# A change to a kernel

A Trainium2 kernel in Tile for eight cores. Each change is traced through the code before it is run; then its result is given, and at the end why.

## The inputs

From the reference program:

~~~python
D_MODEL = 1024
BATCH = 1
SEQ = 2048
DEPTH = 1
CHUNK = 64
Q_BLOCK = 128
SB_HEADS = 16
SB_HEAD_DIM = 64
SB_WIDTH = SB_HEADS * SB_HEAD_DIM
CV_WIDTH = D_MODEL
CV_KERNEL = 31
LN_EPS = 1e-5
DEEPNORM_ALPHA = (2.0 * DEPTH) ** 0.25
DEEPNORM_BETA = (8.0 * DEPTH) ** -0.25
SPLIT_SIZES = (SB_WIDTH, SB_WIDTH, SB_WIDTH, SB_WIDTH, CV_WIDTH, CV_WIDTH, CV_WIDTH, D_MODEL, D_MODEL)
IN_WIDTH = sum(SPLIT_SIZES)
SPLIT_POINTS = tuple(int(i) for i in np.cumsum(SPLIT_SIZES)[:-1])
kernel_name = "stickbreak_conformer_gated_hybrid"
_first_inputs = setup_float32
_narrow_inputs = setup_float32
_drawn_inputs = setup_float32
def setup_float32(seed: int = 0) -> dict:
    key = jax.random.key(0)
    ks = jax.random.split(key, 14)
    n = lambda kk, shape: jax.random.normal(kk, shape, dtype=jnp.float32)
    x = n(ks[0], (BATCH, SEQ, D_MODEL))
    ln_in_g = 1.0 + 0.02 * n(ks[1], (D_MODEL,))
    ln_in_b = 0.02 * n(ks[2], (D_MODEL,))
    w_in = n(ks[3], (DEPTH, D_MODEL, IN_WIDTH)) * D_MODEL ** -0.5
    w_sb_proj = n(ks[4], (DEPTH, SB_WIDTH, D_MODEL)) * (SB_WIDTH ** -0.5) * DEEPNORM_BETA
    conv_w = n(ks[5], (DEPTH, CV_KERNEL, CV_WIDTH)) * CV_KERNEL ** -0.5
    conv_b = 0.02 * n(ks[6], (DEPTH, CV_WIDTH))
    conv_ln_g = 1.0 + 0.02 * n(ks[7], (DEPTH, CV_WIDTH))
    conv_ln_b = 0.02 * n(ks[8], (DEPTH, CV_WIDTH))
    w_cv_proj = n(ks[9], (DEPTH, CV_WIDTH, D_MODEL)) * (CV_WIDTH ** -0.5) * DEEPNORM_BETA
    w_out = n(ks[10], (DEPTH, D_MODEL, D_MODEL)) * (D_MODEL ** -0.5) * DEEPNORM_BETA
    ln_post_g = 1.0 + 0.02 * n(ks[11], (DEPTH, D_MODEL))
    ln_post_b = 0.02 * n(ks[12], (DEPTH, D_MODEL))
    return {"x": x, "ln_in_g": ln_in_g, "ln_in_b": ln_in_b, "w_in": w_in,
            "w_sb_proj": w_sb_proj, "conv_w": conv_w, "conv_b": conv_b,
            "conv_ln_g": conv_ln_g, "conv_ln_b": conv_ln_b, "w_cv_proj": w_cv_proj,
            "w_out": w_out, "ln_post_g": ln_post_g, "ln_post_b": ln_post_b}
def setup_float32(seed=0):
    import zlib
    import numpy as np
    out = dict(_first_inputs(seed))
    spreads = {}
    factors = {'ln_in_b': 2.759,
     'conv_b': 8.0,
     'conv_ln_g': 8.0,
     'conv_ln_b': 8.0,
     'ln_post_g': 2.829,
     'ln_post_b': 2.887}
    for name, (base, spread) in spreads.items():
        noise = np.random.default_rng([zlib.crc32(name.encode()), seed]).standard_normal(out[name].shape)
        drawn = base * np.exp(spread * noise) if base else spread * noise
        out[name] = __import__('jax').numpy.asarray(drawn.astype(out[name].dtype))
    for name, factor in factors.items():
        out[name] = (out[name] * factor).astype(out[name].dtype)
    return out
def setup_float32(seed=0):
    out = dict(_narrow_inputs(seed))
    wider = {'conv_ln_g': 6.74, 'conv_ln_b': 7.01, 'ln_post_g': 3.18, 'ln_post_b': 3.18}
    for name, times in wider.items():
        mean = out[name].mean()
        out[name] = (mean + times * (out[name] - mean)).astype(out[name].dtype)
    return out
def setup_float32(seed=0):
    import zlib
    import numpy as np
    out = dict(_drawn_inputs(seed))
    spreads = {}
    factors = {}
    for name, (base, spread) in spreads.items():
        noise = np.random.default_rng([zlib.crc32(name.encode()), seed]).standard_normal(out[name].shape)
        drawn = base * np.exp(spread * noise) if base else spread * noise
        out[name] = __import__('jax').numpy.asarray(drawn.astype(out[name].dtype))
    for name, factor in factors.items():
        out[name] = (out[name] * factor).astype(out[name].dtype)
    return out
def setup_inputs():
    return {k: jnp.asarray(v).astype(jnp.bfloat16) for k, v in setup_float32(0).items()}
~~~

## The kernel

This version passes the check below.

~~~python
import concourse.bass as bass
import concourse.tile as tile
from concourse import mybir
from concourse.libnrt import ArmIdentity, PhysicalAddress, get_dma_mask_from_physical
from concourse.masks import make_identity
F32 = mybir.dt.float32
BF16 = mybir.dt.bfloat16
F16 = mybir.dt.float16
I32 = mybir.dt.int32
ACT = mybir.ActivationFunctionType
ALU = mybir.AluOpType
GROUPS = [list(range(8))]
EPS = 1e-5
ALPHA = 2.0 ** 0.25
BIG = float(2 ** 31)
CHIP_PHYS = 8
def rank0_of(arm):
    first = int(arm) - int(arm) % CHIP_PHYS
    (p,) = [p for p in range(first, first + CHIP_PHYS) if ArmIdentity(p, n=128).logical % 8 == 0]
    return p
def input_shard_spec():
    return {}
def kernel(tc, ins, outs):
    nc = tc.nc
    x = ins["x"][0]
    w_in = ins["w_in"][0]
    out = outs[0]
    out = out[0] if len(out.shape) == 3 else out
    pid = nc.sync.partition_id()
    gpid = nc.gpsimd.partition_id()
    apid = nc.scalar.partition_id()
    def ksplit(w):
        return w.rearrange("(ko ki) n -> ki ko n", ki=128)
    w_in_k = ksplit(w_in)
    with (
        tc.tile_pool(name="const", bufs=1) as cp,
        tc.tile_pool(name="persist", bufs=1) as pp,
        tc.tile_pool(name="xload", bufs=2) as xp,
        tc.tile_pool(name="small", bufs=4) as sp,
        tc.tile_pool(name="att", bufs=2) as ap,
        tc.tile_pool(name="row", bufs=1) as rp,
        tc.tile_pool(name="psA", bufs=2, space=bass.MemoryType.PSUM) as psA,
        tc.tile_pool(name="psL", bufs=2, space=bass.MemoryType.PSUM) as psL,
        tc.tile_pool(name="psX", bufs=1, space=bass.MemoryType.PSUM) as psX,
        tc.tile_pool(name="psO", bufs=1, space=bass.MemoryType.PSUM) as psO,
    ):
        nc.scalar.preload_act_table_set("natural_log_exp_and_others")
        vec_raw = cp.tile([32, 128], BF16, name="vec_raw")
        xq = []
        wslice = {}
        def load_slice(i, nm, after=None):
            w = pp.tile([128, 8, 128], BF16, name="w" + nm)
            if after is not None:
                after(w[0:1, 0, 0:1])
            nc.sync.dma_start(out=w[:], in_=w_in_k[:, :, bass.ds(i * 1024 + pid * 128, 128)])
            wslice[nm] = w
        def load_x(c, t):
            nc.sync.dma_start(out=t[:], in_=x[512 * c:512 * (c + 1), :].rearrange("(i p) d -> p i d", p=128))
        for c in range(4):
            t = xp.tile([128, 4, 1024], BF16, name="xq")
            if c == 0:
                for i in range(4):
                    nc.sync.dma_start(out=t[:, i, :], in_=x[128 * i:128 * (i + 1), :])
                    if i == 0:
                        for j, nm in enumerate(["ln_in_g", "ln_in_b", "conv_ln_g", "conv_ln_b"]):
                            nc.scalar.dma_start(out=vec_raw[8 * j:8 * (j + 1), :],
                                                in_=ins[nm][:].flatten().rearrange("(ko ki) -> ko ki", ki=128))
                for i, nm in enumerate(["q", "k", "v", "z"]):
                    load_slice(i, nm)
            elif c == 1:
                load_x(1, t)
            xq.append(t)
            if c == 0:
                xs = xp.tile([128, 2, 1024], BF16, name="xs", bufs=1)
                for hf in range(2):
                    nc.scalar.dma_start(out=xs[:, hf, :], in_=x[bass.ds(hf * 1024 + apid * 128, 128), :])
        xo1 = xp.tile([128, 1, 1024], BF16, name="xo1", bufs=1)
        wfull = {}
        def load_full(nm, src, after=None):
            w = pp.tile([128, 8, 1024], BF16, name="wf" + nm, tag="wf", bufs=2)
            if after is not None:
                after(w[0:1, 0, 0:1])
            nc.sync.dma_start(out=w[:], in_=src)
            wfull[nm] = w
        ident = cp.tile([128, 128], BF16, name="ident")
        make_identity(nc, ident[:])
        negU = cp.tile([128, 128], F16, name="negU")
        nc.gpsimd.memset(negU[:], -1.0)
        nc.gpsimd.affine_select(out=negU[:], in_=negU[:], pattern=[[-1, 128]], base=0,
                                channel_multiplier=1, compare_op=ALU.is_ge, fill=0.0)
        negO = cp.tile([128, 128], F16, name="negO")
        nc.gpsimd.memset(negO[:], -1.0)
        mask = cp.tile([128, 2, 512], BF16, name="mask")
        nc.gpsimd.memset(mask[:], BIG)
        for e in range(2):
            nc.gpsimd.affine_select(out=mask[:, e, 0:256], in_=mask[:, e, 0:256], pattern=[[1, 256]],
                                    base=-1 - e, channel_multiplier=-2, compare_op=ALU.is_ge, fill=0.0)
        zero = cp.tile([128, 512], BF16, name="zero")
        nc.vector.memset(zero[:], 0.0)
        def warm(n):
            ps = psL.tile([128, 2, 512], F32, name="L")
            for _ in range(n):
                nc.tensor.matmul(ps[:, 0, :], zero[:, 0:128], zero[:], start=True, stop=True)
        warm(24)
        ones = cp.tile([128, 128], BF16, name="ones")
        nc.gpsimd.memset(ones[:], 1.0 / 1024.0)
        epsc = cp.tile([128, 1], F32, name="epsc")
        nc.vector.memset(epsc[:], EPS)
        vec_ps = psA.tile([128, 512], BF16, name="pA")
        nc.tensor.transpose(vec_ps[:, 0:32], vec_raw[:], ident[0:32, 0:32])
        vecs = cp.tile([128, 32], F32, name="vecs")
        nc.vector.tensor_copy(vecs[:], vec_ps[:, 0:32])
        lin_g, lin_b, cln_g, cln_b = [vecs[:, 8 * i:8 * (i + 1)] for i in range(4)]
        state = {}
        def conv_taps():
            cw_raw = cp.tile([31, 128], BF16, name="cw_raw")
            nc.gpsimd.dma_start(out=cw_raw[:], in_=ins["conv_w"][0][:, bass.ds(gpid * 128, 128)])
            cb_raw = cp.tile([128, 1], BF16, name="cb_raw")
            nc.gpsimd.dma_start(out=cb_raw[:], in_=ins["conv_b"][:].flatten()[bass.ds(gpid * 128, 128)].rearrange("(p o) -> p o", o=1))
            cb = cp.tile([128, 1], F32, name="cb")
            nc.gpsimd.tensor_copy(cb[:], cb_raw[:])
            cw_rep = ap.tile([31, 4, 4, 32], BF16, name="cw_rep", tag="sgo")
            nc.gpsimd.tensor_copy(cw_rep[:].rearrange("k g j c -> k j g c"),
                                  cw_raw[:].rearrange("k (o g c) -> k o g c", o=1, c=32).to_broadcast([31, 4, 4, 32]))
            cz_ps = psA.tile([128, 512], BF16, name="pA")
            for g in range(4):
                nc.tensor.transpose(cz_ps[:, 32 * g:32 * g + 31], cw_rep[:, g, :, :].rearrange("k j c -> k (j c)"), ident[0:31, 0:31])
            cz = cp.tile([128, 4, 36], BF16, name="cz")
            nc.gpsimd.memset(cz[:], 0.0)
            for j in range(4):
                nc.vector.tensor_copy(cz[32 * j:32 * (j + 1), :, 5 - j:36 - j],
                                      cz_ps[32 * j:32 * (j + 1), 0:128].rearrange("p (g k) -> p g k", k=32)[:, :, 0:31])
            i32 = cp.tile([128, 32], BF16, name="i32")
            nc.gpsimd.tensor_tensor(out=i32[:], in0=ident[:, 0:32], in1=ident[:, 32:64], op=ALU.add)
            nc.gpsimd.tensor_tensor(out=i32[:], in0=i32[:], in1=ident[:, 64:96], op=ALU.add)
            nc.gpsimd.tensor_tensor(out=i32[:], in0=i32[:], in1=ident[:, 96:128], op=ALU.add)
            Wc = pp.tile([128, 144, 32], BF16, name="Wc", tag="diag")
            nc.gpsimd.tensor_tensor(out=Wc[:], in0=i32[:].rearrange("p (o c) -> p o c", o=1).to_broadcast([128, 144, 32]),
                                    in1=cz[:].rearrange("p g a -> p (g a)").rearrange("p (a o) -> p a o", o=1).to_broadcast([128, 144, 32]),
                                    op=ALU.mult)
            state["Wc"], state["cb"] = Wc, cb
        rowvecs = {}
        post2 = {}
        res2 = rp.tile([128, 2, 512], BF16, name="res2")
        cmat = cp.tile([128, 2, 64], F32, name="cmat")
        for j in range(2):
            nc.vector.tensor_tensor(out=cmat[:, j, :], in0=ident[:, 0:64], in1=ident[:, 64:128], op=ALU.add)
        nc.vector.tensor_scalar(out=cmat[:], in0=cmat[:], scalar1=0.5, scalar2=None, op0=ALU.mult)
        def load_rest():
            def after(dst):
                nc.vector.tensor_copy(dst, st_all[0:1, 0, 0, 0:1])
            def rowvec(nm):
                t = rp.tile([128, 1024], BF16, name=nm + "_r", tag="grow", bufs=2)
                after(t[0:1, 0:1])
                nc.sync.dma_start(out=t[:], in_=ins[nm][:].flatten().rearrange("(o d) -> o d", o=1).to_broadcast([128, 1024]))
                rowvecs[nm] = t
            after(xq[2][0:1, 0, 0:1])
            load_x(2, xq[2])
            load_slice(5, "cg", after)
            load_slice(4, "cv", after)
            after(xo1[0:1, 0, 0:1])
            nc.vector.tensor_copy(xo1[64:65, 0, 0:1], st_all[64:65, 0, 0, 0:1])
            for i in range(2):
                nc.sync.dma_start(out=xo1[64 * i:64 * (i + 1), 0, :], in_=x[bass.ds(1024 + 512 * i + pid * 64, 64), :])
            rowvec("ln_in_g")
            rowvec("ln_in_b")
            load_full("zcv", w_in_k[:, :, 6144:7168], after)
            load_x(3, xq[3])
            load_full("gsb", w_in_k[:, :, 7168:8192], after)
        def load_rest2():
            load_full("gcv", w_in_k[:, :, 8192:9216])
            load_full("cvp", ksplit(ins["w_cv_proj"][0]))
            load_full("o", ksplit(ins["w_out"][0]))
            for nm in ["ln_post_g", "ln_post_b"]:
                t = rp.tile([128, 1024], BF16, name=nm + "_r", tag="grow", bufs=2)
                nc.sync.dma_start(out=t[:], in_=ins[nm][:].flatten().rearrange("(o d) -> o d", o=1).to_broadcast([128, 1024]))
                rowvecs[nm] = t
                t = rp.tile([128, 512], BF16, name=nm + "_2")
                for j in range(2):
                    nc.sync.dma_start(out=t[64 * j:64 * (j + 1), :],
                                      in_=ins[nm][:].flatten().rearrange("(o d) -> o d", o=1)[:, 512 * j:512 * (j + 1)].to_broadcast([64, 512]))
                post2[nm] = t
        def act(out, in_, func, **kw):
            return nc.scalar.activation(out=out, in_=in_, func=func, **kw)
        def rsqrt(out, var):
            act(out, var, ACT.Ln, bias=epsc[0:var.shape[0], :])
            act(out, out, ACT.Exp, scale=-0.5)
        later = []
        def flush():
            todo = list(later)
            later.clear()
            for f in todo:
                f()
        def sigmoid(out, in_, then=None):
            e = ap.tile([128, 512], BF16, name="sg")
            act(e[:], in_, ACT.Exp, scale=-1.0)
            nc.vector.tensor_scalar(out=e[:], in0=e[:], scalar1=float(2 ** 60), scalar2=None, op0=ALU.min)
            def rest():
                l = e[:].bitcast(F16)
                act(l, e[:], ACT.Ln, bias=1.0)
                act(out, l, ACT.Exp, scale=-1.0)
                if then is not None:
                    then()
            later.append(rest)
        def order_after(inst, prev):
            if prev is not None:
                tc.add_manual_dep(inst.ins, prev.ins.name,
                                  mybir.DependencyInfo(mybir.DependencyClass.NoSync, mybir.DependencyReason.DATA),
                                  reason="one open group per bank")
        def ln_stats(src, a, n, mv):
            for i in range(n):
                st = sp.tile([128, 2, 6], F32, name="st")
                for j in range(2):
                    nc.vector.bn_stats(out=st[:, j, :], in_=src[:, a + i, 512 * j:512 * (j + 1)])
                nc.vector.bn_aggr(out=mv[:, i, :], in_=st[:])
        def ln_apply(dst, src, mean, rstd):
            return nc.vector.tensor_scalar(out=dst, in0=src, scalar1=mean, scalar2=rstd, op0=ALU.subtract, op1=ALU.mult)
        def transpose_tiles(srcs, dst, off, ks, engines, banks=None):
            n = len(srcs)
            per = 4 // n
            for k0 in range(ks.start, ks.stop, per):
                if banks and k0 in banks:
                    ps = banks[k0]
                else:
                    ps = psA.tile([128, 512], BF16, name="pA")
                for a in range(per):
                    for i in range(n):
                        nc.tensor.transpose(ps[:, 128 * (n * a + i):128 * (n * a + i + 1)], srcs[i][:, 128 * (k0 + a):128 * (k0 + a + 1)], ident[:])
                for a in range(per):
                    k = k0 + a
                    src = ps[:, 128 * n * a:128 * n * (a + 1)]
                    if engines[k % len(engines)] == "v":
                        nc.vector.tensor_scalar(out=dst[:, k, off:off + 128 * n], in0=src, scalar1=lin_g[:, k:k + 1],
                                                scalar2=lin_b[:, k:k + 1], op0=ALU.mult, op1=ALU.add)
                    else:
                        act(dst[:, k, off:off + 128 * n], src, ACT.Identity, scale=lin_g[:, k:k + 1], bias=lin_b[:, k:k + 1])
        def proj(w, rhs):
            ps = psA.tile([128, 512], F32, name="pA")
            for k in range(8):
                nc.tensor.matmul(ps[:], w[:, k, :], rhs(k), start=(k == 0), stop=(k == 7))
            return ps
        def proj_groups(lhs, rhs, n, wid):
            ps = psA.tile([128, 512], F32, name="pA")
            prev = None
            for i in range(n):
                for k in range(8):
                    m = nc.tensor.matmul(ps[:, wid * i:wid * (i + 1)], lhs(i, k), rhs(i, k), start=(k == 0), stop=(k == 7))
                    if k == 0:
                        order_after(m, prev)
                prev = m
            return ps
        xT = pp.tile([128, 8, 2048], BF16, name="xT", tag="xT")
        xoT = pp.tile([128, 8, 256], BF16, name="xoT")
        qT = pp.tile([128, 2048], BF16, name="qT")
        kT = [pp.tile([128, 2048], BF16, name="kT%d" % h) for h in range(2)]
        nc.gpsimd.memset(kT[0][64:128, :], 0.0)
        nc.gpsimd.memset(kT[1][0:64, :], 0.0)
        vE = pp.tile([128, 8, 2, 128], BF16, name="vE")
        zs = pp.tile([128, 16, 128], BF16, name="zs")
        u4 = pp.tile([128, 4, 520], BF16, name="u4", tag="uT")
        nc.gpsimd.memset(u4[:, :, 0:8], 0.0)
        def silu(out, ps, copy):
            sg = ap.tile([128, 512], BF16, name="sgo")
            sigmoid(sg[:], ps[:], lambda: nc.gpsimd.tensor_tensor(out=out, in0=out, in1=sg[:], op=ALU.mult))
            copy(out, ps[:])
        def in_q(c):
            ps = proj(wslice["q"], lambda k: xT[:, k, 512 * c:512 * (c + 1)])
            nc.scalar.copy(qT[:, 512 * c:512 * (c + 1)], ps[:])
        def in_k(c):
            ps = proj(wslice["k"], lambda k: xT[:, k, 512 * c:512 * (c + 1)])
            for h, copy in enumerate([nc.scalar.copy, nc.vector.tensor_copy]):
                copy(kT[h][64 * h:64 * (h + 1), 512 * c:512 * (c + 1)], ps[64 * h:64 * (h + 1), :])
        def in_v(c):
            t0 = 512 * c
            ps = proj_groups(lambda i, k: xT[:, k, t0 + 256 * (i // 2) + i % 2:t0 + 256 * (i // 2) + 256:2],
                             lambda i, k: wslice["v"][:, k, :], 4, 128)
            nc.scalar.copy(vE[:, 2 * c:2 * c + 2, :, :].rearrange("p a b n -> p (a b n)"), ps[:])
        def in_z(c):
            t0 = 512 * c
            ps = proj_groups(lambda i, k: xT[:, k, t0 + 128 * i:t0 + 128 * (i + 1)], lambda i, k: wslice["z"][:, k, :], 4, 128)
            silu(zs[:, 4 * c:4 * c + 4, :].rearrange("p a n -> p (a n)"), ps, nc.scalar.copy)
        mv_own = cp.tile([128, 3, 2], F32, name="mv_own")
        st_own = cp.tile([128, 2, 2], F32, name="st_own")
        st_all = cp.tile([128, 8, 2, 2], F32, name="st_all")
        rs1 = cp.tile([128, 1], F32, name="rs1")
        def stats_own():
            for i in range(2):
                ln_stats(xs, i, 1, mv_own[:, i:i + 1, :])
            nc.vector.tensor_copy(st_own[:, :, 0], mv_own[:, 0:2, 0])
            rsqrt(st_own[:, :, 1], mv_own[:, 0:2, 1])
        def stats_exchange():
            flat = st_all[:].rearrange("p r a b -> p r (a b)")
            with tc.collective(replica_groups=GROUPS, shared_outs=[flat], sems=1) as cc:
                (recv,) = cc.sems
                inc = cc.remote_dma_broadcast_einops(flat, st_own[:].rearrange("p a b -> p (a b)"), remote_sem=recv, repeat="R p f -> S p R f")
                cc.wait_inc(recv, inc, acquire=[flat])
        mv0 = cp.tile([128, 4, 2], F32, name="mv0")
        rs0 = cp.tile([128, 4], F32, name="rs0")
        def in_ln0(a):
            ln_stats(xq[0], a, 2, mv0[:, a:a + 2, :])
            rsqrt(rs0[:, a:a + 2], mv0[:, a:a + 2, 1])
            if a == 0:
                nm = cp.tile([128, 2], F32, name="nm0")
                nc.vector.scalar_tensor_tensor(out=nm[:], in0=mv0[:, 0:2, 0], scalar=-1.0, in1=rs0[:, 0:2], op0=ALU.mult, op1=ALU.mult)
                for i in range(2):
                    act(xq[0][:, i, :], xq[0][:, i, :], ACT.Identity, scale=rs0[:, i:i + 1], bias=nm[:, i:i + 1])
                return
            for i in range(a, a + 2):
                ln_apply(xq[0][:, i, :], xq[0][:, i, :], mv0[:, i, 0:1], rs0[:, i:i + 1])
        def in_ln(c, a):
            for i in range(a, a + 2):
                t = 4 * c + i
                state["ln"] = ln_apply(xq[c][:, i, :], xq[c][:, i, :], st_all[:, t % 8, t // 8, 0:1], st_all[:, t % 8, t // 8, 1:2])
        def in_tr0():
            banks = [psA.tile([128, 512], BF16, name="pA")[:] for _ in range(2)]
            for i in range(2):
                t = psL.tile([128, 2, 512], F32, name="L")
                banks += [t[:, j, :].bitcast(BF16)[:, 0:512] for j in range(2)]
            banks.append(psX.tile([128, 512], F32, name="X")[:].bitcast(BF16)[:, 0:512])
            banks.append(psO.tile([128, 4, 128], F32, name="O")[:].rearrange("p a n -> p (a n)").bitcast(BF16)[:, 0:512])
            for i in range(4):
                for k in range(8):
                    nc.tensor.transpose(banks[k][:, 128 * i:128 * (i + 1)], xq[0][:, i, 128 * k:128 * (k + 1)], ident[:])
            for k in range(8):
                if k % 2:
                    nc.vector.tensor_scalar(out=xT[:, k, 0:512], in0=banks[k], scalar1=lin_g[:, k:k + 1], scalar2=lin_b[:, k:k + 1],
                                            op0=ALU.mult, op1=ALU.add)
                else:
                    act(xT[:, k, 0:512], banks[k], ACT.Identity, scale=lin_g[:, k:k + 1], bias=lin_b[:, k:k + 1])
        def in_tr(c, k):
            transpose_tiles([xq[c][:, i, :] for i in range(4)], xT, 512 * c, range(k, k + 2), "av")
        def proj_phases(w, g):
            ps = psA.tile([128, 512], F32, name="pA")
            for k in range(8):
                for j in range(4):
                    nc.tensor.matmul(ps[32 * j:32 * (j + 1), :], w[:, k, 32 * g:32 * (g + 1)], xT[:, k, j::4],
                                     start=(k == 0), stop=(k == 7))
            return ps
        def in_cg(g):
            ps = proj_phases(wslice["cg"], g)
            sg = ap.tile([128, 512], BF16, name="sgo")
            sigmoid(sg[:], ps[:])
            state["sg%d" % g] = sg
        def in_cv(g):
            ps = proj_phases(wslice["cv"], g)
            nc.vector.tensor_tensor(out=u4[:, g, 8:520], in0=ps[:], in1=state["sg%d" % g][:], op=ALU.mult)
        res = rp.tile([128, 2, 1024], BF16, name="res")
        def rows_stats():
            ln_stats(xo1, 0, 1, mv_own[:, 2:3, :])
            later.append(lambda: (rsqrt(rs1[:], mv_own[:, 2:3, 1]), later.append(rows_apply)))
        def rows_apply():
            ln_apply(xs[:, 0, :], xs[:, 0, :], st_own[:, 0, 0:1], st_own[:, 0, 1:2])
            ln_apply(xo1[:, 0, :], xo1[:, 0, :], mv_own[:, 2, 0:1], rs1[:])
        def rows_in(k):
            src = [xs[:, 0, :], xo1[:, 0, :]]
            transpose_tiles(src, xoT, 0, range(k, k + 4), "av")
            hf = k // 4
            nc.gpsimd.tensor_tensor(out=res[:, hf, :], in0=src[hf], in1=rowvecs["ln_in_g"][:], op=ALU.mult)
            nc.gpsimd.tensor_tensor(out=res[:, hf, :], in0=res[:, hf, :], in1=rowvecs["ln_in_b"][:], op=ALU.add)
        def rows_split():
            for i in range(2):
                for j in range(2):
                    nc.sync.dma_start(out=res2[64 * j:64 * (j + 1), i, :], in_=res[64 * i:64 * (i + 1), 1, 512 * j:512 * (j + 1)])
        gg = xp.tile([128, 2, 8, 256], BF16, name="gg", tag="xq")
        yt = xp.tile([128, 1024], F32, name="yt", tag="xq")
        gates = {"zcv": rp.tile([128, 8, 256], BF16, name="gzcv"), "gsb": gg[:, 0], "gcv": gg[:, 1]}
        def gate(nm, o):
            w = wfull[nm]
            ps = proj_groups(lambda i, k: w[:, k, 128 * (o + i):128 * (o + i + 1)], lambda i, k: xoT[:, k, :], 2, 256)
            gv = gates[nm][:, o:o + 2, :].rearrange("p a n -> p (a n)")
            if nm == "zcv":
                if o == 0:
                    conv["ez"] = xp.tile([128, 8, 256], BF16, name="ez", tag="xs", bufs=1)
                ez = conv["ez"][:, o:o + 2, :].rearrange("p a n -> p (a n)")
                nc.vector.tensor_copy(gv, ps[:])
                act(ez, ps[:], ACT.Exp, scale=-1.0)
                nc.vector.tensor_scalar(out=ez, in0=ez, scalar1=BIG, scalar2=1.0, op0=ALU.min, op1=ALU.add)
            else:
                sigmoid(gv, ps[:])
        ustage = pp.tile([128, 8, 256], BF16, name="ustage")
        conv = {}
        def conv_phase(p):
            Wc, cb = state["Wc"], state["cb"]
            ps = psA.tile([128, 512], F32, name="pA")
            for m in range(9):
                for g in range(4):
                    nc.tensor.matmul(ps[32 * g:32 * (g + 1), :], Wc[:, 36 * g + 4 * m + 3 - p, :], u4[:, g, m:m + 512],
                                     start=(m == 0), stop=(m == 8))
            for col, off, wid in ((0, 0, 32), (256, 128, 16), (384, 192, 16)):
                nc.vector.tensor_scalar(out=ustage[:, :, off + p:off + 4 * wid:4],
                                        in0=ps[:, col:col + 8 * wid].rearrange("p (r i) -> p r i", r=8),
                                        scalar1=cb[:], scalar2=None, op0=ALU.add)
        def conv_exchange():
            uall = pp.tile([128, 8, 256], BF16, name="uall", tag="uT")
            conv["uall"] = uall
            with tc.collective(replica_groups=GROUPS, shared_outs=[uall[:]], sems=1) as cc:
                (recv,) = cc.sems
                inc = cc.remote_dma_broadcast_einops(uall[:], ustage[:], remote_sem=recv, rearrange="R P S F -> S P R F")
                cc.wait_inc(recv, inc, acquire=[uall[:]])
        def load_late():
            late = pp.tile([128, 2, 8, 1024], BF16, name="late", tag="xT")
            conv["oall"] = late[:, 0]
            wfull["sbp"] = late[:, 1]
            for r in range(8):
                later.append(lambda r=r: nc.gpsimd.memset(late[:, 0, r, :], 0.0))
            nc.sync.dma_start(out=wfull["sbp"], in_=ksplit(ins["w_sb_proj"][0]))
        def bcn(t, n):
            return t.rearrange("p (o n) -> p o n", o=1).to_broadcast([128, n, 256])
        def conv_ln_mean():
            uall = conv["uall"]
            mu_ps = psA.tile([128, 512], F32, name="pA")
            for k in range(8):
                nc.tensor.matmul(mu_ps[:, 0:256], ones[:], uall[:, k, :], start=(k == 0), stop=(k == 7))
            mu = rp.tile([128, 256], F32, name="mu")
            nc.vector.tensor_copy(mu[:], mu_ps[:, 0:256])
            udq = pp.tile([128, 2, 8, 256], BF16, name="udq", tag="diag")
            conv["ud"], conv["usq"], conv["mu"] = udq[:, 0, :, :], udq[:, 1, :, :], mu
        def conv_ln_sq(a):
            ud, usq = conv["ud"][:, a:a + 4, :], conv["usq"][:, a:a + 4, :]
            nc.vector.tensor_tensor(out=ud, in0=conv["uall"][:, a:a + 4, :], in1=bcn(conv["mu"][:], 4), op=ALU.subtract)
            nc.vector.tensor_tensor(out=usq, in0=ud, in1=ud, op=ALU.mult)
        def conv_ln_var():
            ud, usq = conv["ud"], conv["usq"]
            var_ps = psA.tile([128, 512], F32, name="pA")
            for k in range(8):
                nc.tensor.matmul(var_ps[:, 0:256], ones[:], usq[:, k, :], start=(k == 0), stop=(k == 7))
            cvar = rp.tile([128, 256], F32, name="cvar")
            rstd16 = rp.tile([128, 256], BF16, name="crstd16")
            act(cvar[:], var_ps[:, 0:256], ACT.Ln, bias=epsc[:])
            act(rstd16[:], cvar[:], ACT.Exp, scale=-0.5)
            conv["rstd"] = rstd16
        def conv_gate():
            conv["cT"] = pp.tile([128, 8, 256], BF16, name="cT", tag="ustage")
        def conv_gate1(a):
            d, h = conv["ud"][:, a:a + 4, :], conv["usq"][:, a:a + 4, :]
            nc.vector.tensor_tensor(out=d, in0=d, in1=bcn(conv["rstd"][:], 4), op=ALU.mult)
            for k in range(4):
                nc.vector.tensor_scalar(out=h[:, k, :], in0=d[:, k, :], scalar1=cln_g[:, a + k:a + k + 1], scalar2=cln_b[:, a + k:a + k + 1],
                                        op0=ALU.mult, op1=ALU.add)
            act(d, h, ACT.Exp, scale=-1.0)
            z = gates["zcv"][:, a:a + 4, :]
            nc.gpsimd.tensor_tensor(out=z, in0=h, in1=z, op=ALU.mult)
            def middle():
                nc.vector.tensor_scalar(out=d, in0=d, scalar1=BIG, scalar2=1.0, op0=ALU.min, op1=ALU.add)
                nc.vector.tensor_tensor(out=d, in0=d, in1=conv["ez"][:, a:a + 4, :], op=ALU.mult)
                later.append(rest)
            def rest():
                l = d.bitcast(F16)
                act(l, d, ACT.Ln)
                act(d, l, ACT.Exp, scale=-1.0)
                nc.vector.tensor_tensor(out=conv["cT"][:, a:a + 4, :], in0=z, in1=d, op=ALU.mult)
            later.append(middle)
        def conv_proj(hf, o):
            if o == 0 and hf == 0:
                conv["mcv"] = rp.tile([128, 8, 256], BF16, name="mcv", tag="gzcv")
            cT, mcv = conv["cT"], conv["mcv"]
            w = wfull["cvp"]
            cols = slice(128 * hf, 128 * (hf + 1))
            ps = proj_groups(lambda i, k: w[:, k, 128 * (o + i):128 * (o + i + 1)], lambda i, k: cT[:, k, cols], 4, 128)
            nc.vector.tensor_tensor(out=mcv[:, o:o + 4, cols], in0=ps[:].rearrange("p (a n) -> p a n", n=128),
                                    in1=gates["gcv"][:, o:o + 4, cols], op=ALU.mult)
        PIECES = [(0, 128, 0, 0, 0), (1024, 64, 128, 0, 1), (1536, 64, 192, 64, 1)]
        astage = [rp.tile([128, 8, PIECES[i][1]], BF16, name="astage%d" % i) for i in range(3)]
        piece = [{}, {}, {}]
        def exchange_a(i):
            np_ = PIECES[i][1]
            aall = rp.tile([128, 8, np_], BF16, name="aall%d" % i)
            piece[i]["aall"] = aall
            with tc.collective(replica_groups=GROUPS, shared_outs=[aall[:]], sems=1) as cc:
                (recv,) = cc.sems
                inc = cc.remote_dma_broadcast_einops(aall[:], astage[i][:], remote_sem=recv, rearrange="R P S F -> S P R F")
                cc.wait_inc(recv, inc, acquire=[aall[:]])
            if i == 2:
                for nm in ["mg", "y", "yn"]:
                    piece[i][nm] = piece[1][nm]
            else:
                piece[i]["mg"] = rp.tile([128, 8, 128], BF16, name="mg")
                piece[i]["y"] = yt
                piece[i]["yn"] = rp.tile([128, 1024], BF16, name="yn")
            piece[i]["st"] = sp.tile([128, 2, 6], F32, name="stf")
        def merge(i, o, n):
            _, wid, gc, p0, _ = PIECES[i]
            aall, mg = piece[i]["aall"], piece[i]["mg"]
            w = wfull["sbp"]
            ps = proj_groups(lambda j, k: w[:, k, 128 * (o + j):128 * (o + j + 1)], lambda j, k: aall[:, k, :], n, wid)
            t = ap.tile([128, n, wid], F32, name="mt", bufs=1)
            nc.vector.tensor_tensor(out=t[:], in0=ps[:, 0:n * wid].rearrange("p (a n) -> p a n", n=wid),
                                    in1=gates["gsb"][:, o:o + n, gc:gc + wid], op=ALU.mult)
            nc.vector.tensor_tensor(out=mg[:, o:o + n, p0:p0 + wid], in0=t[:], in1=conv["mcv"][:, o:o + n, gc:gc + wid], op=ALU.add)
        def out_proj(i, j):
            _, wid, _, p0, hf = PIECES[i]
            mg, y, st = piece[i]["mg"], piece[i]["y"], piece[i]["st"]
            ps = psA.tile([128, 512], F32, name="pA")
            rows = slice(p0, p0 + wid)
            for k in range(8):
                nc.tensor.matmul(ps[rows, :], mg[:, k, rows], wfull["o"][:, k, 512 * j:512 * (j + 1)], start=(k == 0), stop=(k == 7))
            nc.vector.scalar_tensor_tensor(out=y[rows, 512 * j:512 * (j + 1)], in0=res[rows, hf, 512 * j:512 * (j + 1)], scalar=ALPHA,
                                           in1=ps[rows, :], op0=ALU.mult, op1=ALU.add)
            nc.vector.bn_stats(out=st[rows, j, :], in_=y[rows, 512 * j:512 * (j + 1)])
        def out_proj2(i):
            _, wid, _, p0, _ = PIECES[i]
            mg = piece[i]["mg"]
            ps = psA.tile([128, 512], F32, name="pA")
            for k in range(8):
                for j in range(2):
                    nc.tensor.matmul(ps[64 * j:64 * (j + 1), :], mg[:, k, p0:p0 + 64], wfull["o"][:, k, 512 * j:512 * (j + 1)],
                                     start=(k == 0), stop=(k == 7))
            y = yt[:, 512 * (i - 1):512 * i]
            nc.vector.scalar_tensor_tensor(out=y, in0=res2[:, i - 1, :], scalar=ALPHA, in1=ps[:], op0=ALU.mult, op1=ALU.add)
            st = sp.tile([128, 6], F32, name="st2")
            nc.vector.bn_stats(out=st[:], in_=y)
            mv = sp.tile([128, 2], F32, name="mv2")
            nc.vector.bn_aggr(out=mv[:], in_=st[:])
            nc.vector.scalar_tensor_tensor(out=mv[:, 1:2], in0=mv[:, 0:1], scalar=mv[:, 0:1], in1=mv[:, 1:2], op0=ALU.mult, op1=ALU.add)
            mps = psA.tile([128, 512], F32, name="pA")
            nc.tensor.matmul(mps[:, 0:2], cmat[:].rearrange("p a b -> p (a b)"), mv[:], start=True, stop=True)
            mt = sp.tile([128, 4], F32, name="mt2")
            nc.vector.tensor_copy(mt[:, 0:2], mps[:, 0:2])
            nc.vector.scalar_tensor_tensor(out=mt[:, 2:3], in0=mt[:, 0:1], scalar=mt[:, 0:1], in1=mt[:, 1:2], op0=ALU.mult, op1=ALU.subtract)
            act(mt[:, 3:4], mt[:, 2:3], ACT.Ln, scale=-1.0, bias=epsc[:])
            act(mt[:, 3:4], mt[:, 3:4], ACT.Exp, scale=-0.5)
            piece[i]["mt"] = mt
        def gather0(oall, yn):
            with tc.collective(replica_groups=GROUPS, shared_outs=[oall], sems=1, alternate_barrier_sems=True) as cc:
                (recv,) = cc.sems
                for arm in tc.SwitchCoreId([mybir.EngineType.Pool], n=128):
                    rank = arm.logical % 8
                    dst = rank0_of(arm)
                    to = PhysicalAddress.from_phys(dst)
                    cc.remote_dma(oall[:, rank, :], yn, remote_sem=recv, pid=to.pnc, routing_id=to.rid,
                                  dma_engine_mask=get_dma_mask_from_physical(int(arm), dst))
                    if rank == 0:
                        first = int(arm) - int(arm) % CHIP_PHYS
                        inc = sum(get_dma_mask_from_physical(p, dst).bit_count() for p in range(first, first + CHIP_PHYS))
                        cc.wait_inc(recv, inc, acquire=[oall])
        def finish2(i):
            row0, wid, _, _, _ = PIECES[i]
            cl = slice(512 * (i - 1), 512 * i)
            y, yn, mt = yt[:, cl], piece[i]["yn"][:, cl], piece[i]["mt"]
            nc.vector.tensor_scalar(out=yn, in0=y, scalar1=mt[:, 0:1], scalar2=mt[:, 3:4], op0=ALU.subtract, op1=ALU.mult)
            nc.vector.tensor_tensor(out=yn, in0=yn, in1=post2["ln_post_g"][:], op=ALU.mult)
            nc.vector.tensor_tensor(out=yn, in0=yn, in1=post2["ln_post_b"][:], op=ALU.add)
            if i == 1:
                oall = pp.tile([128, 8, 512], BF16, name="oall1", tag="diag")
                nc.gpsimd.memset(oall[:], 0.0)
                oall = oall[:]
            else:
                oall = conv["oall"][:, :, cl]
            gather0(oall, yn)
            dst = out[row0:row0 + 512, :].rearrange("(r p) d -> p r d", p=64)
            for j, eng in enumerate([nc.sync, nc.scalar]):
                eng.dma_start(out=dst[:, :, 512 * j:512 * (j + 1)], in_=oall[64 * j:64 * (j + 1)])
        def finish(i):
            row0, wid, _, p0, hf = PIECES[i]
            rows = slice(p0, p0 + wid)
            y, st, yn = piece[i]["y"], piece[i]["st"], piece[i]["yn"]
            mv = sp.tile([128, 2], F32, name="mvf")
            nc.vector.bn_aggr(out=mv[rows, :], in_=st[rows])
            r = sp.tile([128, 1], F32, name="rf")
            act(r[rows, :], mv[rows, 1:2], ACT.Ln, bias=epsc[rows, :])
            act(r[rows, :], r[rows, :], ACT.Exp, scale=-0.5)
            oall = conv["oall"][rows, :, :]
            nc.vector.tensor_scalar(out=yn[:], in0=y[:], scalar1=mv[:, 0:1], scalar2=r[:], op0=ALU.subtract, op1=ALU.mult)
            nc.vector.tensor_tensor(out=yn[:], in0=yn[:], in1=rowvecs["ln_post_g"][:], op=ALU.mult)
            nc.vector.tensor_tensor(out=yn[:], in0=yn[:], in1=rowvecs["ln_post_b"][:], op=ALU.add)
            gather0(oall, yn[:])
            nc.sync.dma_start(out=out[row0:row0 + 8 * wid, :].rearrange("(r p) d -> p r d", p=wid), in_=oall)
        Sacc, Oacc = {}, {}
        def stage_qk(u):
            c, b, h = u["c"], u["b"], u["h"]
            lo, n, t0 = u["lo"], u["n"], 512 * u["c"]
            L = psL.tile([128, 2, 512], F32, name="L")
            for e in range(2):
                nc.tensor.matmul(L[:, e, 0:n], kT[h][:, 256 * b + e:256 * b + 256:2], qT[:, t0 + lo:t0 + 512], start=True, stop=True)
            u["L"] = L
        def stage_e(u):
            c, b, n, L = u["c"], u["b"], u["n"], u["L"]
            E = ap.tile([128, 2, 512], BF16, name="E", bufs=4)
            act(E[:, :, 0:n], L[:, :, 0:n], ACT.Exp, scale=0.125)
            if b >= 2 * c:
                clamp = nc.vector.tensor_tensor(out=E[:, :, 0:n], in0=E[:, :, 0:n], in1=mask[:, :, 0:n], op=ALU.min)
            else:
                clamp = nc.vector.tensor_scalar(out=E[:, :, 0:n], in0=E[:, :, 0:n], scalar1=BIG, scalar2=None, op0=ALU.min)
            order_after(clamp, state.get("ln"))
            nc.vector.scalar_tensor_tensor(out=E[:, 1, 0:n], in0=E[:, 0, 0:n], scalar=1.0, in1=E[:, 1, 0:n], op0=ALU.add, op1=ALU.mult)
            q = ap.tile([128, 512], BF16, name="q")
            nc.vector.tensor_tensor(out=q[:, 0:n], in0=E[:, 0, 0:n], in1=E[:, 1, 0:n], op=ALU.add)
            u["E"], u["q"] = E, q
        def stage_ln(u):
            n = u["n"]
            lp = ap.tile([128, 512], F16, name="lp", bufs=3)
            act(lp[:, 0:n], u["q"][:, 0:n], ACT.Ln, bias=1.0)
            u["lp"] = lp
        def stage1(u):
            c, b, h = u["c"], u["b"], u["h"]
            n, E, lp = u["n"], u["E"], u["lp"]
            S = Sacc.get(h)
            X = psX.tile([128, 512], F32, name="X")
            nc.tensor.matmul(X[:, 0:n], negU[:], lp[:, 0:n], start=True, stop=(b == 2 * c + 1))
            if b == 2 * c:
                nc.tensor.matmul(X[:, 256:512], negO[:], S[:, 256:512], start=False, stop=True)
            elif b < 2 * c:
                nc.tensor.matmul(X[:, 0:n], negO[:], S[:, 0:n], start=False, stop=True)
            C = ap.tile([128, 512], BF16, name="C")
            act(C[:, 0:n], X[:, 0:n], ACT.Exp)
            W = ap.tile([128, 2, 512], BF16, name="W")
            nc.vector.tensor_tensor(out=W[:, :, 0:n], in0=E[:, :, 0:n],
                                    in1=C[:, 0:n].rearrange("p (o n) -> p o n", o=1).to_broadcast([128, 2, n]), op=ALU.mult)
            u["W"] = W
            if b > 0:
                Sn = ap.tile([128, 512], F16, name="S%d" % h)
                if b == 2 * c + 1:
                    nc.gpsimd.tensor_copy(Sn[:, 256:512], lp[:, 0:256])
                elif b == 2 * c:
                    nc.gpsimd.tensor_copy(Sn[:, 0:256], lp[:, 0:256])
                    nc.gpsimd.tensor_tensor(out=Sn[:, 256:512], in0=lp[:, 256:512], in1=S[:, 256:512], op=ALU.add)
                else:
                    nc.gpsimd.tensor_tensor(out=Sn[:], in0=lp[:], in1=S[:], op=ALU.add)
                Sacc[h] = Sn
        def stage2(u):
            c, b, h, lo, W = u["c"], u["b"], u["h"], u["lo"], u["W"]
            if u["first"]:
                O = psO.tile([128, 4, 128], F32, name="O")
                nc.tensor.matmul(O[:].rearrange("p a n -> p (a n)"), zero[:, 0:128], zero[:], start=True, stop=False, skip_group_check=True)
                Oacc[c] = O
            O = Oacc[c]
            for s in range(lo // 128, 4):
                for e in range(2):
                    nc.tensor.matmul(O[:, s, 64 * h:64 * (h + 1)], W[:, e, 128 * s - lo:128 * (s + 1) - lo],
                                     vE[:, b, e, 64 * h:64 * (h + 1)], start=False,
                                     stop=(b == 0 and e == 1), skip_group_check=True)
            if not u["last"]:
                return
            a = ap.tile([128, 4, 128], BF16, name="a", bufs=1)
            nc.vector.tensor_tensor(out=a[:], in0=O[:], in1=zs[:, 4 * c:4 * c + 4, :], op=ALU.mult)
            ps = psA.tile([128, 512], BF16, name="pA")
            for s in range(4):
                nc.tensor.transpose(ps[:, 128 * s:128 * (s + 1)], a[:, s, :], ident[:])
            if c < 2:
                dst = astage[0][:, 4 * c:4 * c + 4, :]
            else:
                dst = astage[c - 1][:]
            nc.scalar.copy(dst.rearrange("p a n -> p (a n)"), ps[:])
            if c > 0:
                exchange_a(c - 1)
        units = []
        for c in range(4):
            for b in range(2 * c + 1, -1, -1):
                for h in range(2):
                    lo = 256 if b == 2 * c + 1 else 0
                    units.append(dict(c=c, b=b, h=h, lo=lo, n=512 - lo, first=(b == 2 * c + 1 and h == 0), last=(b == 0 and h == 1)))
        P = lambda f, *a: (lambda: f(*a))
        def stage_in(c):
            return [P(in_tr, c, k) for k in range(0, 8, 2)] + [P(in_q, c), P(in_k, c), P(in_v, c), P(in_z, c)]
        fills = [
            [P(in_v, 0), P(in_z, 0)] + stage_in(1) + [conv_taps, rows_stats, load_rest2],
            [P(in_ln, 2, 0), P(in_ln, 2, 2)] + stage_in(2) + [P(in_ln, 3, 0), P(in_ln, 3, 2)] + stage_in(3) + [P(rows_in, 0), P(rows_in, 4), rows_split],
            [f for g in range(4) for f in (P(in_cg, g), P(gate, "zcv", 2 * g), P(in_cv, g))] +
            [P(conv_phase, 0), P(gate, "gsb", 0), P(conv_phase, 1), P(gate, "gsb", 2), P(conv_phase, 2), P(conv_phase, 3), conv_exchange,
             P(gate, "gsb", 4), P(gate, "gsb", 6)],
            [load_late, P(gate, "gcv", 0), conv_ln_mean, P(conv_ln_sq, 0), P(gate, "gcv", 2), P(conv_ln_sq, 4), P(gate, "gcv", 4), conv_ln_var,
             conv_gate, P(conv_gate1, 0), P(gate, "gcv", 6), P(conv_gate1, 4), lambda: None, lambda: None] +
            [P(conv_proj, 0, 0), P(conv_proj, 0, 4)] +
            [P(merge, 0, 0, 4), P(merge, 0, 4, 4), P(out_proj, 0, 0), P(out_proj, 0, 1), P(finish, 0)] +
            [P(conv_proj, 1, 0), P(conv_proj, 1, 4), P(merge, 1, 0, 8)],
        ]
        in_ln0(0)
        in_ln0(2)
        in_tr0()
        in_q(0)
        in_k(0)
        stats_own()
        stats_exchange()
        in_ln(1, 0)
        in_ln(1, 2)
        load_rest()
        def at(i, f):
            if 0 <= i < len(units):
                f(units[i])
        def step(pos, fl):
            at(pos + 1, stage_qk)
            at(pos, stage_e)
            flush()
            at(pos - 1, stage_ln)
            for f in fl:
                f()
            at(pos - 2, stage1)
            at(pos - 3, stage2)
        stage_qk(units[0])
        pos = 0
        for c in range(4):
            nu = len([u for u in units if u["c"] == c])
            fl = fills[c]
            for i in range(nu):
                step(pos, fl[i * len(fl) // nu:(i + 1) * len(fl) // nu])
                pos += 1
        step(pos, [])
        step(pos + 1, [])
        step(pos + 2, [])
        flush()
        out_proj2(1)
        finish2(1)
        merge(2, 0, 4)
        merge(2, 4, 4)
        out_proj2(2)
        finish2(2)
~~~

## The check

Each version is built for the chip and then run in the instruction-level simulator with its race detector on. The run must end, and the outputs must be finite and agree with the reference within bounds. A version can fail by a data race, a semaphore race, a deadlock, NaN or inf, wrong values, a read of memory that it has not written, or a refusal by the build. The simulator fills memory that was never written with NaN and refuses most reads of bytes that still belong to an earlier tile. Tile gives a tile its slot at its first write; tiles of one tag take their slots in the order in which the code first writes them, while other ready work may be reordered; a deadlock over slots is found when the kernel is built. The race detector takes semaphore waits and drains, with what follows from them, as order. Queue order serves between TensorE's matmuls and transposes, except in the row-tile case below; on another engine it does not order a compute instruction's write after an earlier compute instruction's read, whatever the distance. It also counts as data races, when nothing orders them, two engines on one PSUM bank and 32-partition quadrant, reads included; two matmuls from different row tiles of one tiling mode into one bank and quadrant; and two Pool instructions in which different Q7 cores both read or both write the same 16 partitions, the cores being counted from each operand's start partition. A wait on an engine's compute instruction covers its earlier compute instructions. Most reads of SBUF or PSUM bytes last written under another tensor's name are refused, padding included.

## Change 1, to the kernel above

~~~diff
--- before.py
+++ after.py
@@ -168,9 +168,6 @@
             load_x(3, xq[3])
             load_full("gsb", w_in_k[:, :, 7168:8192], after)
         def load_rest2():
-            load_full("gcv", w_in_k[:, :, 8192:9216])
-            load_full("cvp", ksplit(ins["w_cv_proj"][0]))
-            load_full("o", ksplit(ins["w_out"][0]))
             for nm in ["ln_post_g", "ln_post_b"]:
                 t = rp.tile([128, 1024], BF16, name=nm + "_r", tag="grow", bufs=2)
                 nc.sync.dma_start(out=t[:], in_=ins[nm][:].flatten().rearrange("(o d) -> o d", o=1).to_broadcast([128, 1024]))
@@ -512,6 +509,9 @@
             mv = sp.tile([128, 2], F32, name="mv2")
             nc.vector.bn_aggr(out=mv[:], in_=st[:])
             nc.vector.scalar_tensor_tensor(out=mv[:, 1:2], in0=mv[:, 0:1], scalar=mv[:, 0:1], in1=mv[:, 1:2], op0=ALU.mult, op1=ALU.add)
+            piece[i]["mv"] = mv
+        def out_stats2(i):
+            mv = piece[i]["mv"]
             mps = psA.tile([128, 512], F32, name="pA")
             nc.tensor.matmul(mps[:, 0:2], cmat[:].rearrange("p a b -> p (a b)"), mv[:], start=True, stop=True)
             mt = sp.tile([128, 4], F32, name="mt2")
@@ -650,16 +650,18 @@
                     lo = 256 if b == 2 * c + 1 else 0
                     units.append(dict(c=c, b=b, h=h, lo=lo, n=512 - lo, first=(b == 2 * c + 1 and h == 0), last=(b == 0 and h == 1)))
         P = lambda f, *a: (lambda: f(*a))
+        load_gcv = P(load_full, "gcv", w_in_k[:, :, 8192:9216])
+        load_cvp = P(load_full, "cvp", ksplit(ins["w_cv_proj"][0]))
+        load_o = P(load_full, "o", ksplit(ins["w_out"][0]))
         def stage_in(c):
             return [P(in_tr, c, k) for k in range(0, 8, 2)] + [P(in_q, c), P(in_k, c), P(in_v, c), P(in_z, c)]
         fills = [
             [P(in_v, 0), P(in_z, 0)] + stage_in(1) + [conv_taps, rows_stats, load_rest2],
             [P(in_ln, 2, 0), P(in_ln, 2, 2)] + stage_in(2) + [P(in_ln, 3, 0), P(in_ln, 3, 2)] + stage_in(3) + [P(rows_in, 0), P(rows_in, 4), rows_split],
-            [f for g in range(4) for f in (P(in_cg, g), P(gate, "zcv", 2 * g), P(in_cv, g))] +
-            [P(conv_phase, 0), P(gate, "gsb", 0), P(conv_phase, 1), P(gate, "gsb", 2), P(conv_phase, 2), P(conv_phase, 3), conv_exchange,
-             P(gate, "gsb", 4), P(gate, "gsb", 6)],
-            [load_late, P(gate, "gcv", 0), conv_ln_mean, P(conv_ln_sq, 0), P(gate, "gcv", 2), P(conv_ln_sq, 4), P(gate, "gcv", 4), conv_ln_var,
-             conv_gate, P(conv_gate1, 0), P(gate, "gcv", 6), P(conv_gate1, 4), lambda: None, lambda: None] +
+            [f for g in range(4) for f in (P(in_cg, g), P(in_cv, g))] + [load_late] +
+            [P(conv_phase, p) for p in range(4)] + [conv_exchange, P(gate, "zcv", 0), P(gate, "zcv", 2)],
+            [P(gate, "zcv", 4), P(gate, "zcv", 6), load_gcv, conv_ln_mean, P(conv_ln_sq, 0), P(gate, "gsb", 0), P(conv_ln_sq, 4), P(gate, "gsb", 2), conv_ln_var,
+             conv_gate, P(gate, "gsb", 4), P(conv_gate1, 0), P(gate, "gsb", 6), load_cvp, P(conv_gate1, 4)] + [P(gate, "gcv", o) for o in range(0, 8, 2)] + [load_o] +
             [P(conv_proj, 0, 0), P(conv_proj, 0, 4)] +
             [P(merge, 0, 0, 4), P(merge, 0, 4, 4), P(out_proj, 0, 0), P(out_proj, 0, 1), P(finish, 0)] +
             [P(conv_proj, 1, 0), P(conv_proj, 1, 4), P(merge, 1, 0, 8)],
@@ -699,8 +701,11 @@
         step(pos + 2, [])
         flush()
         out_proj2(1)
+        warm(6)
+        merge(2, 0, 4)
+        out_stats2(1)
+        merge(2, 4, 4)
         finish2(1)
-        merge(2, 0, 4)
-        merge(2, 4, 4)
         out_proj2(2)
+        out_stats2(2)
         finish2(2)
~~~

### Trace

1. Hunks in diff order.
   - `load_rest2` loses `load_full("gcv")`, `("cvp")` and `("o")` (pool `pp`, tag `wf`, bufs=2). The `grow` and `_2` loads stay.
   - `out_proj2` stops after `mv` and stores `piece[i]["mv"]`. The new `out_stats2` does the `cmat` matmul into a `pA` bank, `mt`, and the Ln/Exp pair.
   - New thunks `load_gcv`, `load_cvp` and `load_o`.
   - `fills[2]`: the zcv gates leave the cg/cv pairs, the gsb gates leave the list, and `load_late` (tag `xT`) moves in.
   - `fills[3]`: takes zcv 4 and 6, the three loads and all gsb gates; loses `load_late` and the two empty lambdas.
   - Tail: `warm(6)` (tag `L`), and `merge(2, ...)` now stands before `finish2(1)`, around `out_stats2(1)`.

2. The `wf` rotation. The order of first writes is zcv, gsb, gcv, cvp, o over two slots. gcv takes zcv's slot: zcv gates 0 and 2 are in `fills[2]`, and 4 and 6 stand before `load_gcv`. cvp takes gsb's slot: gsb gates 0, 2, 4, 6 stand before `load_cvp`. o takes gcv's slot: the `range(0, 8, 2)` gcv gates stand before `load_o`. cvp's slot has no later taker. Each reader follows its load: gcv gates after `load_gcv`, `conv_proj` after `load_cvp`, `out_proj` after `load_o`. This closes.

3. The split of `out_proj2`. `out_stats2(1)` reads `piece[1]["mv"]`, written by `bn_aggr` and the following `scalar_tensor_tensor`. Tag `mv2` has bufs=4 and only two tiles. `mt` is stored before `finish2(i)` reads `piece[i]["mt"]` in both tail calls. In between, `merge(2, 0, 4)` writes `mg[:, o:o+4, 64:128]`, while `out_proj2(1)` read columns 0 to 63; the parts are disjoint. `out_proj2(1)` writes `yt[:, 0:512]` and `out_proj2(2)` writes `yt[:, 512:1024]`. `warm(6)` writes a fresh `L` tile after the last `stage_e` has read its scores, and reads `zero`. This closes.

4. `load_late` in `fills[2]`. Tile `late` takes the slot of `xT`. The last readers of `xT` are the `proj_phases` matmuls `xT[:, k, j::4]` in `in_cg` and `in_cv`; all eight thunks stand before `load_late`. The gates read `xoT`, a different tile. The eight memsets go through `later` and cover `late[:, 0]`; the DMA covers `late[:, 1]`. `conv["oall"]` is first used by `finish(0)`, far later. This closes.

5. Deferred work in `fills[3]`. Length: 9 entries to `conv_ln_var`, then `conv_gate`, gsb4, gate1(0), gsb6, `load_cvp`, gate1(4) make 15, four gcv gates 19, `load_o` 20, then 2 + 5 + 3 = 30. With 16 units the boundaries `i*30//16` are 0, 1, 3, 5, 7, 9, 11, 13, 15, 16, 18, 20, 22, 24, 26, 28, 30.
   - gate1(4) is index 14, so step 7. `middle` runs in step 8's flush and `rest` in step 9's. `conv_proj(0, 0)` is index 20, step 11. `cT` is written in time.
   - gcv6 is index 18, step 10. Its `rest` runs in step 11's flush, ahead of that step's fills. The read of `gates["gcv"]` is in time.
   - gsb6 is index 12, step 6; `merge` is in step 12. This closes too.

6. The same question for `fills[2]`: does each deferred sigmoid get a flush before its reader? The producer is

   `sigmoid(sg[:], ps[:])`

   and inside it only `e` is written at once. The two lines that lead to `out` sit in `rest`:

   `act(out, l, ACT.Exp, scale=-1.0)`, followed by `later.append(rest)`.

   The reader in `in_cv` is `in1=state["sg%d" % g][:]`. In `step`, `flush()` runs once, before `for f in fl: f()`. Thus `in_cg(g)` and `in_cv(g)` must fall in different steps.

7. The slices by hand. The list has 8 + 1 + 4 + 1 + 2 = 16 entries: cg0, cv0, cg1, cv1, cg2, cv2, cg3, cv3, `load_late`, four phases, `conv_exchange`, zcv0, zcv2. For c=2, b runs 5 to 0 with two heads, so nu = 12. The boundaries `i*16//12` are 0, 1, 2, 4, 5, 6, 8, 9, 10, 12, 13, 14, 16.
   - Step 0: [0:1], cg0. Step 1: its flush writes sg0, then cv0 reads it. Good.
   - Step 2: [2:4], 2*16//12 = 2 and 3*16//12 = 4, so cg1 and cv1 both run in this step with no flush between them.
   - Step 3: [4:5], cg2. Step 4: [5:6], cv2. Good.
   - Step 5: [6:8], cg3 and cv3 together again.

   Was that so before? The old list had 21 entries with a zcv gate between cg and cv; its boundaries were 0, 1, 3, 5, 7, 8, 10, 12. The indices of cg1 and cv1 were 3 and 5, in steps 2 and 3; cg3 and cv3 were 9 and 11, in steps 5 and 6. Every pair was split by a flush. Removing the gates has taken that split away for g=1 and g=3.

8. Following g=1. `in_cg(1)` makes a new tile `sg` of tag `sgo` and writes only the tile `e` of tag `sg`. `in_cv(1)` then traces `tensor_tensor(out=u4[:, 1, 8:520], in0=ps, in1=sg)`. No traced instruction has written this `sg`. Dependencies follow the traced order, so the `act(out, l, ...)` of step 3's flush is a later writer that can only be ordered after this read; nothing can turn it into the producer. Does something else fill the tile under its name? The only writer of `out` is in `rest`. The `sgo` slots carry earlier tiles (`cw_rep`, the `silu` results, sg0), and those bytes belong to other tiles. So the operand is either without a slot at its read or holds bytes of an earlier tile. This does not depend on a schedule.

9. Remaining places. `conv["ez"]` (tag `xs`) is first made by zcv0, after `rows_in` has read `xs`; `conv_gate1` reads it after zcv 4 and 6. `gg` takes its `xq` slot at the first gsb write in `fills[3]`, before `out_proj(0, 0)` writes `yt`, so the tag order stands. `conv_ln_sq(4)` in step 3 precedes `conv_ln_var` in step 4, and `conv_gate1(0)` overwrites `usq` in step 6. No further fault appears.

10. Weighing. The `wf` order, the early `load_late`, the split statistics and the tail order all hold. The certain fault is `in_cv(1)` reading `sg` before any write to it, with `in_cv(3)` repeating it. The forecast is a read of a tile that was never written. A build-time complaint about a tile without a slot is the less likely form of the same fault.

Verdict before the run: it reads memory that it has not written, or goes out of bounds (chance of passing: 3 in 100).

### Result

The version read memory that it had not written, or went out of bounds.

~~~text
concourse.bass_interp.WorkerFailure: Worker process crashed during simulation: 1 (exit code 1), 2 (exit code 1), 3 (exit code 1), 4 (exit code 1), 5 (exit code 1), 6 (exit code 1), 7 (exit code 1), 8 (exit code 1)
Worker 1 raised RuntimeError: Attempt to read data for sbuf tensor sgo_1422 (id: 161) accessed memory that's potentially conflicting with
- sgo_1164 (line 260, id: 135)
(The other workers' errors are in this exception's `r
~~~

## Trying a fix

Steps 6 to 8 found this fault: the refused read of sgo_1422 fits the `sg` that `in_cv(1)` reads unwritten, over bytes of sgo_1164. The message is cut. A flush must part `in_cg` from `in_cv` for g=1 and g=3; spacing entries does that without moving the gates back.

~~~diff
--- before.py
+++ after.py
@@ -659,5 +659,5 @@
             [P(in_v, 0), P(in_z, 0)] + stage_in(1) + [conv_taps, rows_stats, load_rest2],
             [P(in_ln, 2, 0), P(in_ln, 2, 2)] + stage_in(2) + [P(in_ln, 3, 0), P(in_ln, 3, 2)] + stage_in(3) + [P(rows_in, 0), P(rows_in, 4), rows_split],
-            [f for g in range(4) for f in (P(in_cg, g), P(in_cv, g))] + [load_late] +
+            [f for g in range(4) for f in (P(in_cg, g), lambda: None, P(in_cv, g))] + [load_late] +
             [P(conv_phase, p) for p in range(4)] + [conv_exchange, P(gate, "zcv", 0), P(gate, "zcv", 2)],
             [P(gate, "zcv", 4), P(gate, "zcv", 6), load_gcv, conv_ln_mean, P(conv_ln_sq, 0), P(gate, "gsb", 0), P(conv_ln_sq, 4), P(gate, "gsb", 2), conv_ln_var,
~~~

The list has 20 entries, with boundaries 0, 1, 3, 5, 6, 8, 10, 11, 13, 15, 16, 18, 20. The cg thunks fall in steps 0, 2, 4, 5 and the cv thunks in steps 1, 3, 5, 7, so each pair has a flush between. Instruction order among the fills is kept, and at most two `sgo` tiles are live. The remaining risk is a second fault, in the late weight loads or the tail, that the crash hid; none shows in the code. Chance of passing: 86 in 100.

The patched version passed the check.

The run confirms that an empty entry between each pair removes the refused read, and the trace's step 10 holds as far as this check goes; the patched version was not run on a chip. The patch cures the fault: each reader now follows the flush that writes its `sg`. It keeps the change whole, but `load_late` moves from step 6 to step 7. A `flush()` at the start of `in_cv` would not depend on the slicing.

## Why change 1 failed

The rule comes from `sigmoid` and `step`: a write left to `later` needs a flush before its reader, and `flush()` runs once, ahead of the step's fills. Before the change, `P(gate, "zcv", 2 * g)` between the pair kept them in different steps. A chip would be harmed too (not run): in program order the multiply takes bytes that are not this group's sigmoid.

The trace in hindsight. The forecast was right. Steps 6 to 8 decided it, and the recount agrees: 16 entries over 12 units, and 21 in the old list.

Step 8 left two outcomes open, "either without a slot at its read or holds bytes of an earlier tile"; the message shows the second, so the build raised no refusal. The patched version leaves the `wf` order, the early `load_late` and the new tail as the change made them, and it passed, which agrees with steps 2 to 4.

To carry over. When entries are added to, removed from or moved in a list of fills that is sliced by `i * len(fl) // nu`, recompute the slices and check that the `flush()` that makes each deferred write still comes before its reader. For `cT` in `conv_gate1` that is the second flush, because `middle` defers `rest` again.
